# A change to a kernel

A Trainium2 kernel in Tile for eight cores. Each change is traced through the code before it is run; then its result is given, and at the end why.

## The inputs

From the reference program:

~~~python
D_MODEL = 1024
BATCH = 1
SEQ = 1024
DEPTH = 2
N_A = DEPTH // 2
N_B = DEPTH - N_A
HEAD_DIM = 64
N_HEADS = D_MODEL // HEAD_DIM
N_META = 16
BLOCK = 128
PAD = BLOCK - N_META
D_DECAY_LORA = max(32, int(round(1.8 * D_MODEL ** 0.5 / 32)) * 32)
D_AAA_LORA = max(32, int(round(1.8 * D_MODEL ** 0.5 / 32)) * 32)
D_MV_LORA = max(32, int(round(1.3 * D_MODEL ** 0.5 / 32)) * 32)
D_GATE_LORA = max(32, int(round(0.6 * D_MODEL ** 0.8 / 32)) * 32)
D_FF = int(math.ceil(8 * D_MODEL / 3 / 256)) * 256
CONV_WIDTH = 3
GN_EPS = 64e-5
RMS_EPS = 1e-6
kernel_name = "yoco_rwkv7_stickbreaking_hybrid"
~~~

The reference program's inputs, by name, type and shape, before any split over the cores:

~~~text
x: bfloat16 [1, 1024, 1024]
meta_tokens: bfloat16 [16, 1024]
norm_mix_g: bfloat16 [2, 1024]
norm_ffn_g: bfloat16 [2, 1024]
ffn_up: bfloat16 [2, 1024, 5632]
ffn_conv_w: bfloat16 [2, 3, 5632]
ffn_conv_b: bfloat16 [2, 5632]
ffn_down: bfloat16 [2, 2816, 1024]
rw_mix: bfloat16 [1, 6, 1024]
rw_wr: bfloat16 [1, 1024, 1024]
rw_wk: bfloat16 [1, 1024, 1024]
rw_wv: bfloat16 [1, 1024, 1024]
rw_wo: bfloat16 [1, 1024, 1024]
rw_w0: bfloat16 [1, 1024]
rw_w1: bfloat16 [1, 1024, 64]
rw_w2: bfloat16 [1, 64, 1024]
rw_a0: bfloat16 [1, 1024]
rw_a1: bfloat16 [1, 1024, 64]
rw_a2: bfloat16 [1, 64, 1024]
rw_g1: bfloat16 [1, 1024, 160]
rw_g2: bfloat16 [1, 160, 1024]
rw_kk: bfloat16 [1, 1024]
rw_ka: bfloat16 [1, 1024]
rw_rk: bfloat16 [1, 16, 64]
rw_lnx_g: bfloat16 [1, 1024]
rw_lnx_b: bfloat16 [1, 1024]
rw_v0: bfloat16 [0, 1024]
rw_v1: bfloat16 [0, 1024, 32]
rw_v2: bfloat16 [0, 32, 1024]
kv_norm_g: bfloat16 [1024]
sb_wk: bfloat16 [1024, 1024]
sb_wv: bfloat16 [1024, 1024]
sb_wq: bfloat16 [1, 1024, 1024]
sb_wo: bfloat16 [1, 1024, 1024]
final_norm_g: bfloat16 [1024]
~~~

## The kernel

This version passes the check below.

~~~python
from contextlib import ExitStack
import numpy as np
import concourse.bass as bass
from concourse import mybir
from concourse.kernels.custom_comms.mesh import tile_mesh_alltoall_device
from concourse.libnrt import PhysicalAddress, get_dma_mask_from_physical, logical_to_physical_core_id
AF = mybir.ActivationFunctionType
OP = mybir.AluOpType
BF = mybir.dt.bfloat16
HF = mybir.dt.float16
F32 = mybir.dt.float32
G8 = [list(range(8))]
L, D, NM, T, NC_ = 1040, 1024, 16, 130, 8
E0 = T + 4
E1 = T + 2
FF, F2 = 2816, 5632
C = 64
NCH = 17
LP = NCH * C
NPAIR = 9
LN2 = float(np.log(2.0))
GN_EPS, RMS_EPS = 64e-5, 1e-6
def input_shard_spec():
    ax = ("core_a", "core_b", "hbm")
    return {
        "rw_kk": (None, ax),
        "rw_ka": (None, ax),
        "rw_rk": (None, ax, None),
        "rw_lnx_g": (None, ax),
        "rw_lnx_b": (None, ax),
    }
def _consts():
    p = np.arange(128)[:, None]
    c = np.arange(128)[None, :]
    same = (p // 64) == (c // 64)
    ident = (p == c).astype(np.float32)
    pm, cm = p % 64, np.arange(64)[None, :]
    lt, le, gt = ((pm < cm).astype(np.float32), (pm <= cm).astype(np.float32), (pm > cm).astype(np.float32))
    bones = same.astype(np.float32)
    i64 = ((p % 64) == np.arange(64)[None, :]).astype(np.float32)
    nst = -(p > c).astype(np.float32)
    nstc = -(p <= c).astype(np.float32)
    am = (p < c).astype(np.float32)
    parts = dict(ident=ident, mask=np.concatenate([lt, le, lt, le, gt], 1), bones=bones, i64=i64, nst=nst, nstc=nstc, am=am)
    offs, cols, o = {}, [], 0
    for k, v in parts.items():
        offs[k] = (o, v.shape[1])
        cols.append(v)
        o += v.shape[1]
    return np.ascontiguousarray(np.concatenate(cols, 1).astype(np.float16)), offs
def kernel(tc, ins, outs):
    nc = tc.nc
    V, A, P, PE = nc.vector, nc.scalar, nc.gpsimd, nc.tensor
    pid = nc.partition_id()
    s1 = (pid + 7) // 8
    flip = [0]
    def evac(out, in_):
        flip[0] ^= 1
        if flip[0]:
            A.copy(out, in_)
        else:
            V.tensor_copy(out, in_)
    cnp, coff = _consts()
    cdram = nc.inline_tensor(cnp, name="consts")
    cpool = tc.sbuf_pool(name="cpool", bufs=1)
    wpool = tc.sbuf_pool(name="wpool", bufs=12)
    with cpool as cp, wpool as wp:
        def slab_rows(w2d, k0, n=4, gate=None, gate_fn=None):
            t = wp.tile([128, 4, 1024], BF, name="slab", tag="slab")
            if gate is not None:
                (gate_fn or P.tensor_copy)(t[0:1, 0, 0:1], gate)
            nc.sync.dma_start(out=t[:, 0:n, :], in_=w2d[k0 * 128:(k0 + n) * 128, :].rearrange("(k p) n -> p k n", p=128))
            return t
        def slab_cols(w2d, c0, gate=None):
            t = wp.tile([128, 8, 512], BF, name="slabc", tag="slab")
            if gate is not None:
                P.tensor_copy(t[0:1, 0, 0:1], gate)
            nc.sync.dma_start(out=t[:], in_=w2d[:, c0:c0 + 512].rearrange("(k p) n -> p k n", p=128))
            return t
        def two(w2d, gate=None, gate_fn=None):
            return [slab_rows(w2d, 0, gate=gate, gate_fn=gate_fn), slab_rows(w2d, 4)]
        def ksl(slabs, kt, m):
            return slabs[kt // 4][:, kt % 4, m * 128:(m + 1) * 128]
        cst = cp.tile([128, cnp.shape[1]], HF, name="cst")
        A.dma_start(out=cst[:, 0:128], in_=cdram[:, 0:128])
        A.preload_act_table_set("natural_log_exp_and_others")
        def cc(name):
            o, n = coff[name]
            return cst[:, o:o + n]
        ident = cc("ident")
        identb = cp.tile([128, 128], BF, name="identb")
        V.tensor_copy(identb[:], ident)
        ones = cp.tile([128, 128], BF, name="ones")
        V.memset(ones[:], 1.0)
        mb = cp.tile([128, E0], BF, name="mb")
        V.memset(mb[:], 1.0)
        V.memset(mb[:, 0:2], 0.0)
        epsr = cp.tile([128, 1], F32, name="epsr")
        V.memset(epsr[:], RMS_EPS)
        epsg = cp.tile([128, 1], F32, name="epsg")
        V.memset(epsg[:], GN_EPS)
        bkk = cp.tile([128, 1], F32, name="bkk")
        V.memset(bkk[:], 10.0 * LN2)
        H = cp.tile([128, 8, E0], F32, name="H")
        VT = cp.tile([128, 112], F32, name="VT")
        CV = [cp.tile([128, 4, 44], F32, name=f"CV{i}") for i in range(2)]
        YG = cp.tile([128, 4 + LP], HF, name="YG")
        V.memset(YG[:, 0:4], 0.0)
        rstack = ExitStack()
        rp = rstack.enter_context(tc.sbuf_pool(name="rcv", bufs=1))
        rcv = {}
        for nme in "kvrg":
            rcv[nme] = rp.tile([128, LP], HF, name=f"r_{nme}")
            P.memset(rcv[nme][:, L:LP], 0.0)
        rwa = rp.tile([128, 2, LP], HF, name="r_wa")
        P.memset(rwa[:, :, L:LP], 0.0)
        p1stack = ExitStack()
        p1 = p1stack.enter_context(tc.sbuf_pool(name="p1", bufs=1))
        AR = p1.tile([128, 2, LP], BF, name="AR")
        ARc = AR[:].rearrange("p a (c s) -> p a c s", s=C)
        PP = p1.tile([128, NCH, C + 1], F32, name="PP")
        aF = p1.tile([128, NCH, C], HF, name="aF")
        bt = p1.tile([128, NCH, C], BF, name="bt")
        kt = p1.tile([128, NCH, C], BF, name="kt")
        bh = p1.tile([128, NCH, C], HF, name="bh")
        kh = p1.tile([128, NCH, C], HF, name="kh")
        bvb = p1.tile([128, LP], HF, name="bvb")
        SS = p1.tile([128, NCH + 1, C], HF, name="SS")
        ch = lambda t: t[:].rearrange("p (c s) -> p c s", s=C)
        fl = lambda t: t[:].rearrange("p c s -> p (c s)")
        by8 = lambda ap: ap[:, 0:L].rearrange("p (r t) -> p r t", r=8)
        rv = {n: ch(rcv[n]) for n in rcv}
        pieces = [(0, 512), (512, 512), (1024, 64)]
        ET = mybir.EngineType
        with tc.sbuf_pool(name="p0", bufs=1) as sp, tc.psum_pool(name="q0", bufs=8) as pp, tc.manual_schedule(engines={ET.PE, ET.Activation, ET.DVE, ET.SP}):
            def bank(dt=F32):
                return pp.tile([128, 512 if dt is F32 else 1024], dt, name="bk", tag="bk")
            xa = sp.tile([128, 1024], BF, name="xa")
            xm = sp.tile([22, 1024], BF, name="xm")
            offx = nc.s_assert_within(pid * T - 20 * s1, 0, 890, skip_runtime_bounds_check_because="core 0 starts at 0, core 7 at 890")
            xin = ins["x"][0]
            vA = sp.tile([64, 128], BF, name="vA")
            vB = sp.tile([37, 128], BF, name="vB")
            nc.sync.dma_start(out=xa[:], in_=xin[bass.ds(offx, 128), :])
            nc.sync.dma_start(out=xm[0:6, :], in_=xin[bass.ds(offx + 128, 6), :])
            nc.sync.dma_start(out=xm[6:22, :], in_=ins["meta_tokens"][:, :])
            A.dma_start(out=vA[0:16, :], in_=ins["norm_mix_g"][:].flatten().rearrange("(r p) -> r p", p=128))
            A.dma_start(out=vA[16:64, :], in_=ins["rw_mix"][:].flatten().rearrange("(r p) -> r p", p=128))
            w1t = sp.tile([128, 8, 64], BF, name="w1t")
            a1t = sp.tile([128, 8, 64], BF, name="a1t")
            g1t = sp.tile([128, 8, 160], BF, name="g1t")
            w2t = sp.tile([65, 1024], BF, name="w2t")
            a2t = sp.tile([65, 1024], BF, name="a2t")
            g2a = sp.tile([128, 1024], BF, name="g2a")
            g2b = sp.tile([32, 1024], BF, name="g2b")
            nc.sync.dma_start(out=w1t[:], in_=ins["rw_w1"][0].rearrange("(k p) n -> p k n", p=128))
            nc.sync.dma_start(out=a1t[:], in_=ins["rw_a1"][0].rearrange("(k p) n -> p k n", p=128))
            nc.sync.dma_start(out=g1t[:], in_=ins["rw_g1"][0].rearrange("(k p) n -> p k n", p=128))
            nc.sync.dma_start(out=w2t[0:64, :], in_=ins["rw_w2"][0])
            nc.sync.dma_start(out=a2t[0:64, :], in_=ins["rw_a2"][0])
            nc.sync.dma_start(out=w2t[64:65, :], in_=ins["rw_w0"][:])
            nc.sync.dma_start(out=a2t[64:65, :], in_=ins["rw_a0"][:])
            wk = two(ins["rw_wk"][0])
            wr = [slab_rows(ins["rw_wr"][0], 0)]
            nc.sync.dma_start(out=cst[:, 128:], in_=cdram[:, 128:])
            wr.append(slab_rows(ins["rw_wr"][0], 4))
            def vec(nm, r0, n):
                nc.sync.dma_start(out=vB[r0:r0 + n, :], in_=ins[nm][:].flatten().rearrange("(r p) -> r p", p=128))
            for i, nm in enumerate(("rw_kk", "rw_ka", "rw_rk", "rw_lnx_g", "rw_lnx_b")):
                vec(nm, 32 + i, 1)
            wv = [slab_rows(ins["rw_wv"][0], 0)]
            for nm, r0, n in (("norm_ffn_g", 0, 16), ("kv_norm_g", 16, 8), ("final_norm_g", 24, 8)):
                vec(nm, r0, n)
            wv.append(slab_rows(ins["rw_wv"][0], 4))
            nc.sync.dma_start(out=g2a[:], in_=ins["rw_g2"][0, 0:128, :])
            nc.sync.dma_start(out=g2b[:], in_=ins["rw_g2"][0, 128:160, :])
            cvr = sp.tile([88, 2, 2, 128], BF, name="cvr")
            for l in range(2):
                nc.sync.dma_start(out=cvr[:, l, 0, :], in_=ins["ffn_conv_w"][l, 0:2, :].flatten().rearrange("(r p) -> r p", p=128))
                nc.sync.dma_start(out=cvr[0:44, l, 1, :], in_=ins["ffn_conv_w"][l, 2, :].rearrange("(r p) -> r p", p=128))
                nc.sync.dma_start(out=cvr[44:88, l, 1, :], in_=ins["ffn_conv_b"][l, :].rearrange("(r p) -> r p", p=128))
            P.memset(kh[:], 1.0)
            P.memset(kh[:, :, 0:1], 0.0)
            P.memset(SS[:, 0, :], 0.0)
            P.memset(PP[:, :, 0:1], 1.0)
            b = bank(BF)
            PE.transpose(b[:, 0:64], vA[:], identb[0:64, 0:64])
            vt = sp.tile([128, 64], F32, name="vt")
            vtb = sp.tile([128, 64], BF, name="vtb")
            V.tensor_copy(vt[:], b[:, 0:64])
            V.tensor_copy(vtb[:], b[:, 0:64])
            V.tensor_copy(VT[:, 0:16], vt[:, 0:16])
            sq = sp.tile([128, 1024], BF, name="sq")
            ss = sp.tile([128, 2], F32, name="ss")
            V.memset(ss[:], 1.0)
            A.activation(sq[:], xa[:], AF.Square, accum_out=ss[:, 0:1])
            nm_ = sp.tile([22, 1024], HF, name="nm_")
            V.scalar_tensor_tensor(nm_[:], xm[:], 1.0, xm[:], OP.mult, OP.mult, accum_out=ss[0:22, 1:2])
            rs = sp.tile([128, 2], F32, name="rs")
            A.activation(rs[:], ss[:], AF.Ln, scale=1.0 / D, bias=epsr[:])
            A.activation(rs[:], rs[:], AF.Exp, scale=-0.5)
            na = sp.tile([128, 1024], HF, name="na")
            V.tensor_scalar(na[:], xa[:], rs[:, 0:1], None, OP.mult)
            V.tensor_scalar(nm_[:], xm[:], rs[0:22, 1:2], None, OP.mult)
            def vb(i, n, k=8):
                return vtb[:, i:i + k].unsqueeze(2).to_broadcast([128, k, n])
            xpn = sp.tile([128, 8, 154], HF, name="xpn")
            V.memset(xpn[:, :, 0:4], 0.0)
            b2 = bank(HF)
            for k in range(8):
                PE.transpose(b2[:, k * 22:(k + 1) * 22], nm_[:, k * 128:(k + 1) * 128], ident[0:22, 0:22])
            for q in range(2):
                b = bank(HF)
                for k in range(4 * q, 4 * q + 4):
                    PE.transpose(b[:, (k % 4) * 128:(k % 4 + 1) * 128], na[:, k * 128:(k + 1) * 128], ident)
                if q == 0:
                    V.tensor_tensor(xpn[:, 0:4, 20:148], b[:, 0:512].rearrange("p (k t) -> p k t", k=4), vb(0, 128, 4), OP.mult)
                else:
                    for k in range(4, 8):
                        A.activation(xpn[:, k, 20:148], b[:, (k % 4) * 128:(k % 4 + 1) * 128], AF.Copy, scale=vt[:, k:k + 1])
            b2v = b2[:, 0:176].rearrange("p (k t) -> p k t", k=8)
            V.tensor_tensor(xpn[:, :, 148:154], b2v[:, :, 0:6], vb(0, 6), OP.mult)
            V.tensor_tensor(xpn[:, :, 4:20], b2v[:, :, 6:22], vb(0, 16), OP.mult)
            off = 20 * s1
            ng = sp.tile([128, 8, T], HF, name="ng")
            dx = sp.tile([128, 8, T], HF, name="dx")
            V.tensor_copy(ng[:], xpn[:, :, bass.ds(off + 4, T)])
            V.tensor_tensor(dx[:], xpn[:, :, bass.ds(off + 3, T)], ng[:], OP.subtract)
            def mix_tile():
                return sp.tile([128, 8, T], HF, name="mx", tag="mx", bufs=4)
            def mixed_v(i):
                m = mix_tile()
                for k in range(8):
                    V.scalar_tensor_tensor(m[:, k, :], dx[:, k, :], vt[:, 16 + 8 * i + k:17 + 8 * i + k], ng[:, k, :], OP.mult, OP.add)
                return m
            def mixed_a(i):
                m = mix_tile()
                for k in range(8):
                    A.activation(m[:, k, :], dx[:, k, :], AF.Copy, scale=vt[:, 16 + 8 * i + k:17 + 8 * i + k])
                V.tensor_tensor(m[:], m[:], ng[:], OP.add)
                return m
            def mixed_p(i):
                m = mix_tile()
                P.tensor_tensor(m[:], dx[:], vb(16 + 8 * i, T), OP.mult)
                P.tensor_tensor(m[:], m[:], ng[:], OP.add)
                return m
            sndt = [wp.tile([128, 4096], HF, name="slabh", tag="slab") for _ in range(2)]
            snd = {}
            swa = sndt[0][:, 0:16 * T].rearrange("p (a k t) -> p a k t", k=8, a=2)
            for i, nme in enumerate("krvg"):
                o = 16 * T if i == 0 else (i - 1) * 8 * T
                snd[nme] = sndt[1 if i else 0][:, o:o + 8 * T].rearrange("p (k t) -> p k t", k=8)
            def a2a(nme):
                tile_mesh_alltoall_device(tc, by8(rcv[nme]), snd[nme], replica_groups=G8)
            xg = mixed_p(5)
            xw = mixed_v(1)
            xaa = mixed_a(4)
            b = bank()
            for k in range(8):
                PE.matmul(b[0:64, 0:T], w1t[:, k, :], xw[:, k, :], start=(k == 0), stop=(k == 7))
            b2 = bank()
            for k in range(8):
                PE.matmul(b2[0:64, 0:T], a1t[:, k, :], xaa[:, k, :], start=(k == 0), stop=(k == 7))
            tw = sp.tile([65, T], HF, name="tw")
            ta = sp.tile([65, T], HF, name="ta")
            V.memset(tw[64:65, :], 1.0)
            V.memset(ta[64:65, :], 1.0)
            A.activation(tw[0:64, :], b[0:64, 0:T], AF.Tanh)
            A.copy(ta[0:64, :], b2[0:64, 0:T])
            xk = mixed_v(2)
            for ia, (nme, w2, tt, sc) in enumerate((("w", w2t, tw, -0.5 * float(np.exp(-0.5))), ("a", a2t, ta, -0.5))):
                tmp = sp.tile([128, 8, T], F32, name="tmp", bufs=2)
                for g in range(3):
                    m0, n = 3 * g, min(3, 8 - 3 * g)
                    b = bank()
                    for j in range(n):
                        PE.matmul(b[:, j * T:(j + 1) * T], w2[:, (m0 + j) * 128:(m0 + j + 1) * 128], tt[:], start=True, stop=True)
                    A.activation(tmp[:, m0:m0 + n, :], b[:, 0:n * T].rearrange("p (m t) -> p m t", m=n), AF.Tanh, scale=0.5)
                V.tensor_scalar(swa[:, ia], tmp[:], sc, sc, OP.mult, OP.add)
            tile_mesh_alltoall_device(tc, rwa[:, :, 0:L].rearrange("p a (r t) -> p a r t", r=8), swa, "R P a S F -> S P a R F", replica_groups=G8)
            b = bank()
            for k in range(8):
                PE.matmul(b[:, 0:T], g1t[:, k, 0:128], xg[:, k, :], start=(k == 0), stop=(k == 7))
            b2 = bank()
            for k in range(8):
                PE.matmul(b2[0:32, 0:T], g1t[:, k, 128:160], xg[:, k, :], start=(k == 0), stop=(k == 7))
            tg1 = sp.tile([128, T], HF, name="tg1")
            tg2 = sp.tile([32, T], HF, name="tg2")
            A.activation(tg1[:], b[:, 0:T], AF.Tanh, scale=0.5)
            A.activation(tg2[:], b2[0:32, 0:T], AF.Tanh, scale=0.5)
            A.preload_act_table_set("natural_log_exp_and_others")
            P.tensor_scalar(tg1[:], tg1[:], 0.5, 0.5, OP.mult, OP.add)
            P.tensor_scalar(tg2[:], tg2[:], 0.5, 0.5, OP.mult, OP.add)
            xr = mixed_p(0)
            xv = mixed_v(3)
            def proj(dst, slabs, src, g0=0, g1=3):
                for g in range(g0, g1):
                    m0, n = 3 * g, min(3, 8 - 3 * g)
                    b = bank()
                    for j in range(n):
                        for k in range(8):
                            PE.matmul(b[:, j * T:(j + 1) * T], ksl(slabs, k, m0 + j), src[:, k, :], start=(k == 0), stop=(k == 7))
                    evac(dst[:, m0:m0 + n, :], b[:, 0:n * T].rearrange("p (m t) -> p m t", m=n))
            proj(snd["k"], wk, xk)
            a2a("k")
            xpr = sp.tile([128, 8, 154], BF, name="xpr")
            P.memset(xpr[:, :, 0:4], 0.0)
            b = bank(BF)
            for k in range(8):
                PE.transpose(b[:, k * 128:(k + 1) * 128], xa[:, k * 128:(k + 1) * 128], identb[:])
            b2 = bank(BF)
            for k in range(8):
                PE.transpose(b2[:, k * 22:(k + 1) * 22], xm[:, k * 128:(k + 1) * 128], identb[0:22, 0:22])
            A.copy(xpr[:, :, 20:148], b[:].rearrange("p (k t) -> p k t", k=8))
            b2v = b2[:, 0:176].rearrange("p (k t) -> p k t", k=8)
            A.copy(xpr[:, :, 148:154], b2v[:, :, 0:6])
            A.copy(xpr[:, :, 4:20], b2v[:, :, 6:22])
            P.tensor_copy(H[:], xpr[:, :, bass.ds(off, E0)])
            b = bank(BF)
            PE.transpose(b[:, 0:37], vB[:], identb[0:37, 0:37])
            V.tensor_copy(VT[:, 16:53], b[:, 0:37])
            kkv, kav, rkv, lgv, lbv = (VT[:, 48 + i:49 + i] for i in range(5))
            cum = wp.tile([128, 2048], F32, name="slabf", tag="slab")[:, 0:LP]
            Pinv = wp.tile([128, 2048], F32, name="slabf", tag="slab")[:, 0:LP].rearrange("p (c s) -> p c s", s=C)
            rn = wp.tile([128, 2048], F32, name="slabf", tag="slab")[:, 0:LP]
            hb = wp.tile([128, 4096], HF, name="slabh", tag="slab")
            kknf, nbf = (hb[:, i * LP:(i + 1) * LP] for i in (1, 2))
            V.memset(nbf[:, L:LP], 0.0)
            Ph, kkn, nb = (hb[:, i * LP:(i + 1) * LP].rearrange("p (c s) -> p c s", s=C) for i in range(3))
            cumc = cum.rearrange("p (c s) -> p c s", s=C)
            V.tensor_tensor_scan(cum, fl(kh), rwa[:, 0, :], 0.0, OP.mult, OP.add)
            A.activation(PP[:, :, 1:C + 1], cumc, AF.Exp)
            A.activation(Pinv, cumc, AF.Exp, scale=-1.0)
            kam = sp.tile([128, 2], F32, name="kam")
            V.tensor_scalar(kam[:, 0:1], kav, -1.0, None, OP.mult)
            V.tensor_scalar(kam[:, 1:2], kav, -1.0, 1.0, OP.mult, OP.add)
            t1 = aF
            V.tensor_scalar(by8(fl(t1)), by8(rwa[:, 1, :]), kam[:, 0:1], kam[:, 1:2], OP.mult, OP.add)
            proj(snd["r"], wr, xr)
            a2a("r")
            k2 = sp.tile([128, NCH, C], HF, name="k2")
            V.memset(fl(k2)[:, L:LP], 0.0)
            V.tensor_tensor(by8(fl(k2)), by8(rcv["k"]), by8(fl(t1)), OP.mult)
            ksq = bt
            A.activation(fl(ksq), rcv["k"][:], AF.Square, scale=kkv)
            V.tensor_tensor(Ph, Pinv, PP[:, :, C:C + 1].to_broadcast([128, NCH, C]), OP.mult)
            proj(snd["v"], wv, xv, 0, 1)
            for o, n in pieces:
                b = bank()
                PE.matmul(b[:, 0:n], cc("bones"), fl(ksq)[:, o:o + n], start=True, stop=True)
                V.tensor_scalar(rn[:, o:o + n], b[:, 0:n], 1e-24, float(2.0 ** 20), OP.max, OP.mult)
            A.activation(rn, rn, AF.Ln)
            A.activation(rn, rn, AF.Exp, scale=-0.5, bias=bkk[:])
            P.tensor_tensor(kh[:], k2[:], Ph, OP.mult)
            V.tensor_tensor(kt[:], k2[:], Pinv, OP.mult)
            proj(snd["v"], wv, xv, 1, 3)
            a2a("v")
            V.scalar_tensor_tensor(kkn.rearrange("p c s -> p (c s)"), rcv["k"][:], kkv, rn, OP.mult, OP.mult)
            V.tensor_tensor(by8(nbf), by8(kknf), by8(rwa[:, 1, :]), OP.mult)
            V.tensor_tensor(aF[:], kkn, PP[:, :, 0:C], OP.mult)
            V.tensor_tensor(bt[:], nb, Pinv, OP.mult)
            A.copy(ARc[:, 0], aF[:])
            P.tensor_tensor(bh[:], nb, Ph, OP.mult)
            for g in range(3):
                m0, n = 3 * g, min(3, 8 - 3 * g)
                b = bank()
                for j in range(n):
                    PE.matmul(b[:, j * T:(j + 1) * T], g2a[:, (m0 + j) * 128:(m0 + j + 1) * 128], tg1[:], start=True, stop=False)
                    PE.matmul(b[:, j * T:(j + 1) * T], g2b[:, (m0 + j) * 128:(m0 + j + 1) * 128], tg2[:], start=False, stop=True)
                A.copy(snd["g"][:, m0:m0 + n, :], b[:, 0:n * T].rearrange("p (m t) -> p m t", m=n))
            a2a("g")
            V.tensor_tensor(ARc[:, 1], rv["r"], PP[:, :, 1:C + 1], OP.mult)
            for l in range(2):
                b = bank(BF)
                PE.transpose(b[:, 0:88], cvr[:, l, 0, :], identb[0:88, 0:88])
                PE.transpose(b[:, 88:176], cvr[:, l, 1, :], identb[0:88, 0:88])
                A.copy(CV[l][:], b[:, 0:176].rearrange("p (a m) -> p a m", a=4))
            P.tensor_tensor(ch(bvb), rv["r"], k2[:], OP.mult)
            brk = p1.tile([128, 128], HF, name="brk")
            V.tensor_scalar(brk[:], cc("bones"), rkv, None, OP.mult)
            mones = p1.tile([128, 128], HF, name="mones")
            V.tensor_scalar(mones[:], cc("bones"), 1.0 / 64, None, OP.mult)
            wo0 = two(ins["rw_wo"][0], rcv["v"][0:1, 0:1], A.copy)
        with ExitStack():
            np_ = [128] * 8 + [64]
            flat = lambda t: t[:].rearrange("p c s -> p (c s)")
            btf, ktf, bhf, khf, aFf = flat(bt), flat(kt), flat(bh), flat(kh), flat(aF)
            with tc.sbuf_pool(name="p1b", bufs=5) as st, tc.psum_pool(name="q1b", bufs=8) as pp:
                def b1(dt=F32):
                    return pp.tile([128, 512 if dt is F32 else 1024], dt, name="b1", tag="b1")
                load = {"A": 0.0, "V": 0.0}
                def ev(out, in_, cols):
                    ca, cv = load["A"] + cols * 0.83 + 60, load["V"] + cols * 1.04 + 65
                    if ca <= cv:
                        load["A"] = ca
                        A.copy(out, in_)
                    else:
                        load["V"] = cv
                        V.tensor_copy(out, in_)
                def mm(out, l, r, start=False):
                    PE.matmul(out, l, r, start=start, stop=True, skip_group_check=True)
                hsl = [slice(64 * h, 64 * h + 64) for h in range(2)]
                def scan_chunk(c, QG):
                    j = c % 2
                    b = b1()
                    for h in range(2):
                        mm(b[hsl[h], 0:64], ident[hsl[h], hsl[h]], QG[hsl[h], j, 2, :], True)
                    for h in range(2):
                        mm(b[hsl[h], 0:64], QG[hsl[h], j, 0, :], SS[hsl[h], c, :])
                    V.scalar_tensor_tensor(SS[:, c + 1, :], SS[:, c, :], PP[:, c, C:C + 1], b[:, 0:64], OP.mult, OP.add)
                    load["V"] += 200
                def finish(g, y):
                    o, n = ((0, 512), (512, 384), (896, 192))[g]
                    mu = b1()
                    PE.matmul(mu[:, 0:n], mones[:], y[:, 0:n], start=True, stop=True)
                    V.tensor_tensor(y[:, 0:n], y[:, 0:n], mu[:, 0:n], OP.subtract)
                    y2 = st.tile([128, 512], BF, name="y2", bufs=1)
                    A.activation(y2[:, 0:n], y[:, 0:n], AF.Square)
                    yield
                    bb = b1()
                    PE.matmul(bb[:, 0:n], brk[:], bvb[:, o:o + n], start=True, stop=True)
                    bo = st.tile([128, 512], HF, name="bo", bufs=1)
                    V.tensor_tensor(bo[:, 0:n], bb[:, 0:n], rcv["v"][:, o:o + n], OP.mult)
                    va = b1()
                    PE.matmul(va[:, 0:n], mones[:], y2[:, 0:n], start=True, stop=True)
                    rs2 = st.tile([128, 512], F32, name="rs2", bufs=1)
                    A.activation(rs2[:, 0:n], va[:, 0:n], AF.Ln, bias=epsg[:])
                    rs3 = st.tile([128, 512], HF, name="rs3", bufs=1)
                    A.activation(rs3[:, 0:n], rs2[:, 0:n], AF.Exp, scale=-0.5)
                    yield
                    V.scalar_tensor_tensor(y[:, 0:n], y[:, 0:n], lgv, rs3[:, 0:n], OP.mult, OP.mult)
                    V.scalar_tensor_tensor(y[:, 0:n], bo[:, 0:n], lbv, y[:, 0:n], OP.add, OP.add)
                    P.tensor_tensor(YG[:, 4 + o:4 + o + n], y[:, 0:n], rcv["g"][:, o:o + n], OP.mult)
                ys = [None] * 3
                def pair(p):
                    n = np_[p]
                    t0 = 128 * p
                    nch = n // 64
                    cd = [(c, d) for d in range(2) for c in range(nch)]
                    MK = st.tile([128, 2, 5, 64], HF, name="MK", bufs=9)
                    for d in range(2):
                        b = b1()
                        bv = b[:, 0:320].rearrange("p (a t) -> p a t", a=5)
                        for o in (0, 2, 4):
                            for c in range(nch):
                                hs = hsl[c ^ d]
                                tt = slice(t0 + 64 * c, t0 + 64 * c + 64)
                                if o < 4:
                                    mm(bv[hsl[c], o:o + 2, :], (ktf if o else btf)[hs, tt], AR[hs, :, tt], o == 0)
                                else:
                                    mm(bv[hsl[c], 4, :], AR[hs, 0, tt], btf[hs, tt])
                        V.tensor_tensor(MK[0:n, d], bv[0:n], cc("mask")[0:n].rearrange("p (a t) -> p a t", a=5), OP.mult)
                    load["V"] += 800
                    yield
                    TM = st.tile([128, 4, 128], HF, name="TM", bufs=9)
                    b = b1(HF)
                    for i, src in enumerate((rcv["v"][:, t0:t0 + n], aFf[:, t0:t0 + n], bhf[:, t0:t0 + n], khf[:, t0:t0 + n])):
                        PE.transpose(b[0:n, i * 128:(i + 1) * 128], src, ident)
                    ev(TM[0:n], b[0:n, 0:512].rearrange("p (a c) -> p a c", a=4), 512)
                    def np_tile():
                        b = b1()
                        return b[:, 0:384].rearrange("p (h a t) -> p h a t", h=2, a=3), st.tile([128, 2, 3, 64], HF, name="NP", bufs=16)
                    bv, cur = np_tile()
                    for c, d in cd:
                        mm(bv[hsl[c], d, 0, :], MK[hsl[c], d, 0, :], MK[hsl[c], d, 4, :], d == 0)
                    for c, d in cd:
                        mm(bv[hsl[c], d, 1, :], MK[hsl[c], d, 4, :], MK[hsl[c], d, 0, :])
                    for c in range(nch):
                        mm(bv[hsl[c], :, 2, :], ident[hsl[c], hsl[c]], MK[hsl[c], :, 0, :])
                    for c in range(nch):
                        mm(bv[hsl[c], :, 2, :], ident[hsl[c], hsl[c]], cc("i64")[hsl[c]].unsqueeze(1).to_broadcast([64, 2, 64]))
                    ev(cur[0:n], bv[0:n], 384)
                    yield
                    for it in range(1, 5):
                        bv, nxt = np_tile()
                        last = it == 4
                        for c, d in cd:
                            mm(bv[hsl[c], d, 1 if last else 0, :], cur[hsl[c], d, 1, :], cur[hsl[c], d, 0, :], d == 0)
                        lo = 2 if last else 1
                        for c, d in cd:
                            mm(bv[hsl[c], d, lo:3, :], cur[hsl[c], d, 0, :], cur[hsl[c], d, lo:3, :])
                        for c in range(nch):
                            mm(bv[hsl[c], :, 2, :], ident[hsl[c], hsl[c]], cur[hsl[c], :, 2, :])
                        lo = 1 if last else 0
                        ev(nxt[0:n, :, lo:3, :], bv[0:n, :, lo:3, :], 128 * (3 - lo))
                        cur = nxt
                        yield
                    b = b1()
                    bv = b[:, 0:256].rearrange("p (a h t) -> p a h t", a=2, h=2)
                    TX = st.tile([128, 2, 2, 64], HF, name="TX", bufs=6)
                    UW = st.tile([128, 2, 128], HF, name="UW", bufs=6)
                    QG = st.tile([128, 2, 4, 64], HF, name="QG", bufs=9)
                    for c, d in cd:
                        mm(bv[hsl[c], 0, d, :], cur[hsl[c], d, 1, :], cur[hsl[c], d, 2, :], d == 0)
                    for c in range(nch):
                        mm(bv[hsl[c], 0], ident[hsl[c], hsl[c]], cur[hsl[c], :, 2, :])
                    for c, d in cd:
                        mm(bv[hsl[c], 1, d, :], MK[hsl[c], d, 2, :], TM[hsl[c], 0, hsl[c ^ d]])
                    ev(TX[0:n], bv[0:n], 256)
                    yield
                    b = b1()
                    bv = b[:, 0:256].rearrange("p (h a t) -> p h a t", h=2, a=2)
                    for c, d in cd:
                        mm(bv[hsl[c], d, 0, :], TX[hsl[c], 0, d, :], TX[hsl[c], 1, d, :], d == 0)
                    for c, d in cd:
                        mm(bv[hsl[c], d, 1, :], TX[hsl[c], 0, d, :], TM[hsl[c], 1, hsl[c ^ d]])
                    ev(UW[0:n].rearrange("p h (a t) -> p h a t", a=2), bv[0:n], 256)
                    yield
                    bc = [b1() for _ in range(nch)]
                    for i in range(6):
                        if nch == 1 and i in (0, 2, 3):
                            continue
                        for d in range(2):
                            for c in range(nch):
                                hs, rs_ = hsl[c ^ d], hsl[c]
                                U, W = UW[rs_, d, 0:64], UW[rs_, d, 64:128]
                                TMi = lambda a: TM[rs_, a, hs]
                                l, r, o = ((W, TMi(2), 0), (W, MK[rs_, d, 1, :], 1), (TMi(2), U, 2), (TMi(3), TMi(0), 2), (U, MK[rs_, d, 1, :], 3), (TMi(0), MK[rs_, d, 3, :], 3))[i]
                                mm(bc[c][hs, 64 * o:64 * o + 64], l, r, i == 0 or (nch == 1 and i == 1))
                    for c in range(nch):
                        if nch == 2:
                            ev(QG[:, c].rearrange("p a t -> p (a t)"), bc[c][:, 0:256], 256)
                        else:
                            for o in (1, 3):
                                ev(QG[:, c, o, :], bc[c][:, 64 * o:64 * o + 64], 64)
                    yield
                    ready[p] = post(p, n, nch, QG)
                def post(p, n, nch, QG):
                    for c in range(2 * p, min(2 * p + nch, NCH - 1)):
                        scan_chunk(c, QG)
                        yield
                    g = 0 if p < 4 else 1 if p < 7 else 2
                    if ys[g] is None:
                        ys[g] = st.tile([128, 512], HF, name="ysb", bufs=3)
                    b = b1()
                    o = (p - (0, 4, 7)[g]) * 128
                    for j in range(nch):
                        tt = slice(128 * p + 64 * j, 128 * p + 64 * j + 64)
                        for h in range(2):
                            mm(b[hsl[h], 64 * j:64 * j + 64], SS[hsl[h], 2 * p + j, :], QG[hsl[h], j, 1, :], j == 0)
                        for h in range(2):
                            mm(b[hsl[h], 64 * j:64 * j + 64], SS[hsl[h], 2 * p + j, :], AR[hsl[h], 1, tt])
                    V.tensor_tensor(ys[g][:, o:o + n].rearrange("p (a t) -> p a t", t=64), b[:, 0:n].rearrange("p (a t) -> p a t", t=64), QG[:, 0:nch, 3, :], OP.add)
                    load["V"] += 200
                    if p in (3, 6, 8):
                        yield
                        yield from finish(g, ys[g])
                ready = {}
                order = [0, 1, 2, 3, 4, 5, 6, 7, 8]
                live, tick, done, tail = [], 0, 0, []
                while live or order or done < NPAIR or tail:
                    if order:
                        live.append(pair(order.pop(0)))
                    tick += 1
                    for gen in list(live):
                        if next(gen, "end") == "end":
                            live.remove(gen)
                    if done in ready and len(tail) < 3:
                        tail.append(ready.pop(done))
                        done += 1
                    for gen in list(tail):
                        if next(gen, "end") == "end":
                            tail.remove(gen)
        p1stack.close()
        rstack.close()
        def a2a_tokens(sp, bank, src_ap, ne, name):
            snd = sp.tile([128, 8, ne], HF, name="snd" + name)
            V.tensor_copy(snd[:], src_ap)
            wb = bank()
            for _ in range(9):
                PE.matmul(wb[:, 0:3 * ne], ones[:], snd[:, 0:3, :], start=True, stop=True)
            r = sp.tile([128, 8, ne], HF, name="rcv" + name)
            tile_mesh_alltoall_device(tc, r[:], snd[:], replica_groups=G8)
            return r
        def windows(buf, start, ne):
            a = buf[:, start:start + ne].unsqueeze(1).to_broadcast([128, 8, ne])
            return bass.AP(a.tensor, a.offset, [a.ap[0], [T, 8], [1, ne]])
        def add_proj(sp, bank, slabs, src, hv, ne):
            for g in range(3):
                m0, n = 3 * g, min(3, 8 - 3 * g)
                b = bank()
                for j in range(n):
                    for k in range(8):
                        PE.matmul(b[:, j * ne:(j + 1) * ne], ksl(slabs, k, m0 + j), src[:, k, :], start=(k == 0), stop=(k == 7))
                V.tensor_tensor(hv[:, m0:m0 + n, :], hv[:, m0:m0 + n, :], b[:, 0:n * ne].rearrange("p (m t) -> p m t", m=n), OP.add)
        def rstd(sp, bank, hv, ne, warm=0):
            b = bank()
            sq = sp.tile([128, 8, E0], BF, name="sqn")
            for k0, k1 in ((0, 3), (3, 6), (6, 8)):
                A.activation(sq[:, k0:k1, 0:ne], hv[:, k0:k1, :], AF.Square)
                for k in range(k0, k1):
                    PE.matmul(b[:, 0:ne], ones[:], sq[:, k, 0:ne], start=(k == 0), stop=(k == 7))
            wb = bank()
            for _ in range(warm):
                PE.matmul(wb[:, 0:3 * ne], ones[:], sq[:, 0:3, 0:ne], start=True, stop=True)
            r = sp.tile([128, E0], F32, name="rstd")
            A.activation(r[:, 0:ne], b[:, 0:ne], AF.Ln, scale=1.0 / D, bias=epsr[:])
            A.activation(r[:, 0:ne], r[:, 0:ne], AF.Exp, scale=-0.5)
            return r
        def prescaled(sp, hv, gi, ne, name):
            t = sp.tile([128, 8, ne], F32, name=name)
            for k in range(8):
                V.tensor_scalar(t[:, k, :], hv[:, k, :], VT[:, gi + k:gi + k + 1], None, OP.mult)
            return t
        def normed(out, hg, r, ne):
            for k in (0, 2, 4, 6):
                V.tensor_tensor(out[:, k:k + 2, :], hg[:, k:k + 2, :], r[:, 0:ne].unsqueeze(1).to_broadcast([128, 2, ne]), OP.mult)
        fw = {}
        def ffn_loads(lay, n0=0, n1=17, gate=None):
            up, dn = ins["ffn_up"][lay], ins["ffn_down"][lay]
            cb, dsl = fw.setdefault(lay, ({}, {}))
            for n, i in list(enumerate((0, 5, 6, "d0", 1, 7, "d1", 2, 8, "d2", 3, 9, "d3", 4, 10, "d4", "d5")))[n0:n1]:
                gt = gate if n < 10 else None
                if isinstance(i, int):
                    cb[i] = slab_cols(up, 512 * i, gt)
                else:
                    j = int(i[1])
                    dsl[j] = slab_rows(dn, 4 * j, min(4, 22 - 4 * j), gate=gt)
        def ffn(lay, hv, ne, mask, extra=None):
            no = ne - 2
            if lay == 0:
                ffn_loads(0)
            cb, dsl = fw[lay]
            if extra is not None:
                extra()
            with tc.sbuf_pool(name="ff", bufs=1) as sp, tc.psum_pool(name="fq", bufs=5) as pp, tc.manual_schedule(engines={mybir.EngineType.Activation}):
                def bank():
                    return pp.tile([128, 512], F32, name="bk", tag="bk")
                hg = prescaled(sp, hv, 16 + 8 * lay, ne, "hg")
                r = rstd(sp, bank, hv, ne, 5)
                A.preload_act_table_set("silu_and_others")
                if mask is not None:
                    V.tensor_tensor(r[:, 0:ne], r[:, 0:ne], mask, OP.mult)
                hn = sp.tile([128, 8, ne], HF, name="hn")
                normed(hn, hg, r, ne)
                act = sp.tile([128, 22, no], HF, name="act")
                acc = [pp.tile([128, 512], F32, name=f"acc{i}", bufs=1) for i in range(3)]
                w = CV[lay]
                pre = {}
                early = (0, 22, 1, 23)
                for m in early:
                    pre[m] = bank()
                for k in range(8):
                    for m in early:
                        PE.matmul(pre[m][:, 0:ne], cb[m // 4][:, k, (m % 4) * 128:(m % 4) * 128 + 128], hn[:, k, :], start=(k == 0), stop=(k == 7))
                def conv(m):
                    b = pre[m] if m in pre else bank()
                    for k in range(0 if m not in pre else 8, 8):
                        PE.matmul(b[:, 0:ne], cb[m // 4][:, k, (m % 4) * 128:(m % 4) * 128 + 128], hn[:, k, :], start=(k == 0), stop=(k == 7))
                    t = sp.tile([128, no], F32, name="cv", bufs=8)
                    A.activation(t[:], b[:, 2:ne], AF.Identity, scale=w[:, 2, m:m + 1], bias=w[:, 3, m:m + 1])
                    V.scalar_tensor_tensor(t[:], b[:, 1:ne - 1], w[:, 1, m:m + 1], t[:], OP.mult, OP.add)
                    V.scalar_tensor_tensor(t[:], b[:, 0:no], w[:, 0, m:m + 1], t[:], OP.mult, OP.add)
                    return t
                def gated(i, tg, tv):
                    sg = sp.tile([128, no], F32, name="sg", bufs=4)
                    A.activation(sg[:], tg[:], AF.Silu)
                    V.tensor_tensor(act[:, i, :], sg[:], tv[:], OP.mult)
                def down(i):
                    for m in range(8):
                        PE.matmul(acc[m // 3][:, (m % 3) * no:(m % 3) * no + no], dsl[i // 4][:, i % 4, m * 128:(m + 1) * 128], act[:, i, :], start=(i == 0 and m % 3 == 0), stop=(i == 21), skip_group_check=True)
                hist = []
                for i in range(22):
                    tg = conv(i)
                    tv = conv(22 + i)
                    hist.append((i, tg, tv))
                    if i >= 1:
                        gated(*hist[i - 1])
                    if i >= 3:
                        down(i - 3)
                gated(*hist[21])
                A.preload_act_table_set("natural_log_exp_and_others")
                for i in range(19, 22):
                    down(i)
                ho = hv[:, :, 2:ne]
                for g in range(3):
                    n = min(3, 8 - 3 * g)
                    V.tensor_tensor(ho[:, 3 * g:3 * g + n, :], ho[:, 3 * g:3 * g + n, :], acc[g][:, 0:n * no].rearrange("p (m t) -> p m t", m=n), OP.add)
            return ho
        with tc.sbuf_pool(name="w0", bufs=1) as sp, tc.psum_pool(name="w0q", bufs=4) as pp:
            bank = lambda: pp.tile([128, 512], F32, name="bk", tag="bk")
            yr = a2a_tokens(sp, bank, windows(YG, 0, E0), E0, "y")
            add_proj(sp, bank, wo0, yr, H, E0)
        rstack = ExitStack()
        rp = rstack.enter_context(tc.sbuf_pool(name="rcv1", bufs=1))
        rkq = rp.tile([128, 2, L], HF, name="r1_kq")
        rcv = {"v": rp.tile([128, L], HF, name="r1_v"), "k": rkq[:, 0, :], "q": rkq[:, 1, :]}
        OG = rp.tile([128, 2 + L], HF, name="OG")
        V.memset(OG[:, 0:2], 0.0)
        wstack = ExitStack()
        wp2 = wstack.enter_context(tc.sbuf_pool(name="wpool2", bufs=1))
        wsb = {}
        def load_qkv():
            for n, w in (("k", ins["sb_wk"]), ("q", ins["sb_wq"][0]), ("v", ins["sb_wv"])):
                wsb[n] = []
                for i in range(2):
                    t = wp2.tile([128, 4, 1024], BF, name=f"w2_{n}{i}")
                    P.tensor_copy(t[0:1, 0, 0:1], H[0:1, 7, 0:1])
                    nc.sync.dma_start(out=t[:], in_=w[i * 512:(i + 1) * 512, :].rearrange("(k p) n -> p k n", p=128))
                    wsb[n].append(t)
        h2 = ffn(0, H, E0, None, load_qkv)
        wo1 = two(ins["sb_wo"][0])
        with tc.sbuf_pool(name="qk", bufs=1) as sp, tc.psum_pool(name="qkp", bufs=4) as pp, tc.manual_schedule(engines={mybir.EngineType.Activation}):
            bank = lambda: pp.tile([128, 512], F32, name="bk", tag="bk")
            ho = h2[:, :, 2:E1]
            hgk = prescaled(sp, ho, 32, T, "hgk")
            hgq = prescaled(sp, ho, 8, T, "hgq")
            r = rstd(sp, bank, ho, T, 5)
            A.preload_act_table_set("softplus")
            skq = sp.tile([128, 2, 8, T], HF, name="skq")
            xkv = sp.tile([128, 8, T], HF, name="xkv")
            xq = sp.tile([128, 8, T], HF, name="xq")
            normed(xkv, hgk, r, T)
            normed(xq, hgq, r, T)
            for nme, src in (("k", xkv), ("q", xq), ("v", xkv)):
                dst = sp.tile([128, 8, T], HF, name="s1v") if nme == "v" else skq[:, "kq".index(nme)]
                for g in range(3):
                    m0, n = 3 * g, min(3, 8 - 3 * g)
                    b = bank()
                    for j in range(n):
                        for k in range(8):
                            PE.matmul(b[:, j * T:(j + 1) * T], ksl(wsb[nme], k, m0 + j), src[:, k, :], start=(k == 0), stop=(k == 7))
                    bv = b[:, 0:n * T].rearrange("p (m t) -> p m t", m=n)
                    if nme == "q":
                        A.mul(dst[:, m0:m0 + n, :], bv, 0.125)
                    else:
                        evac(dst[:, m0:m0 + n, :], bv)
                if nme == "q":
                    tile_mesh_alltoall_device(tc, rkq[:].rearrange("p a (r t) -> p a r t", r=8), skq[:], "R P a S F -> S P a R F", replica_groups=G8)
                elif nme == "v":
                    tile_mesh_alltoall_device(tc, rcv["v"][:].rearrange("p (r t) -> p r t", r=8), dst[:], replica_groups=G8)
        wstack.close()
        ffn_loads(1, 0, 17, rcv["v"][0:1, 0:1])
        groups = [(0, 384), (384, 384), (768, 272)]
        with tc.sbuf_pool(name="at", bufs=1) as sp, tc.psum_pool(name="atq", bufs=3) as pp, tc.manual_schedule(engines={mybir.EngineType.Activation}):
            vtok = sp.tile([128, 9, 128], HF, name="vtok")
            for g in range(2):
                ks = range(8 * g, min(9, 8 * g + 8))
                b = pp.tile([128, 1024], HF, name="O", bufs=2)
                for k in ks:
                    n = min(128, L - 128 * k)
                    PE.transpose(b[0:n, (k % 8) * 128:(k % 8) * 128 + 128], rcv["v"][:, 128 * k:128 * k + n], ident)
                n = 128 if g == 0 else 16
                V.tensor_copy(vtok[0:n, ks[0]:ks[-1] + 1, :], b[0:n, 0:128 * len(ks)].rearrange("p (k c) -> p k c", c=128))
            am2 = cc("am").unsqueeze(1).to_broadcast([128, 2, 128])
            units = {}
            for q0, qn in groups:
                for kb in range((q0 + qn - 1) // 128, -1, -1):
                    kn = min(128, L - 128 * kb)
                    qs = max(q0, 128 * kb)
                    n = q0 + qn - qs
                    diag = 128 * kb >= q0
                    dn_ = min(128, n)
                    z = pp.tile([128, 2, 512], F32, name="z2")
                    for h in range(2):
                        hs = slice(64 * h, 64 * h + 64)
                        PE.matmul(z[0:kn, h, 0:n], rcv["k"][hs, 128 * kb:128 * kb + kn], rcv["q"][hs, qs:qs + n], start=True, stop=True)
                    ls = sp.tile([128, 2, n], HF, name=f"ls{q0}_{kb}")
                    sb_ = sp.tile([128, 2, n], HF, name=f"sb{q0}_{kb}")
                    if (q0, kb) in ((384, 1), (768, 5), (768, 3), (768, 1)):
                        A.activation(sb_[0:kn], z[0:kn, :, 0:n], AF.Softplus)
                        A.activation(ls[0:kn], z[0:kn, :, 0:n], AF.Softplus, scale=-1.0)
                        units[q0, kb] = (kn, qs, n, diag, dn_, ls, sb_)
                        continue
                    s32 = sp.tile([128, 2, 384], F32, name="s32", bufs=3)
                    A.activation(s32[0:kn, :, 0:n], z[0:kn, :, 0:n], AF.Softplus)
                    V.tensor_tensor(ls[0:kn], s32[0:kn, :, 0:n], z[0:kn, :, 0:n], OP.subtract)
                    if diag:
                        P.tensor_tensor(sb_[0:kn, :, 0:dn_], s32[0:kn, :, 0:dn_], am2[0:kn, :, 0:dn_], OP.mult)
                        if n > dn_:
                            P.tensor_copy(sb_[0:kn, :, dn_:n], s32[0:kn, :, dn_:n])
                    else:
                        P.tensor_copy(sb_[0:kn], s32[0:kn, :, 0:n])
                    units[q0, kb] = (kn, qs, n, diag, dn_, ls, sb_)
            A.preload_act_table_set("natural_log_exp_and_others")
            state = []
            for q0, qn in groups:
                state.append(dict(q0=q0, qn=qn, kbs=list(range((q0 + qn - 1) // 128, -1, -1)), first=True))
            def step(sd):
                q0, qn = sd["q0"], sd["qn"]
                if sd["first"]:
                    sd["D"] = pp.tile([128, 2, 512], F32, name="z2")
                    sd["O"] = pp.tile([128, 512], F32, name="O", bufs=2)
                kb = sd["kbs"].pop(0)
                kn, qs, n, diag, dn_, ls, sb_ = units[q0, kb]
                Dt, O = sd["D"], sd["O"]
                c0 = qs - q0
                for h in range(2):
                    PE.matmul(Dt[:, h, c0:qn], cc("nst")[0:kn, :], sb_[0:kn, h, :], start=sd["first"], stop=True, skip_group_check=True)
                e = sp.tile([128, 2, 384], F32, name="e", bufs=3)
                V.tensor_tensor(e[0:kn, :, 0:n], Dt[0:kn, :, c0:qn], ls[0:kn], OP.subtract)
                if kb > 0:
                    for h in range(2):
                        PE.matmul(Dt[:, h, c0:qn], cc("nstc")[0:kn, :], sb_[0:kn, h, :], start=False, stop=True, skip_group_check=True)
                wt = sp.tile([128, 2, 384], HF, name="wt", bufs=3)
                A.activation(wt[0:kn, :, 0:n], e[0:kn, :, 0:n], AF.Exp)
                if diag:
                    P.tensor_tensor(wt[0:kn, :, 0:dn_], wt[0:kn, :, 0:dn_], am2[0:kn, :, 0:dn_], OP.mult)
                for h in range(2):
                    hs = slice(64 * h, 64 * h + 64)
                    PE.matmul(O[hs, c0:qn], vtok[0:kn, kb, hs], wt[0:kn, h, 0:n], start=sd["first"], stop=True, skip_group_check=True)
                sd["first"] = False
                if not sd["kbs"]:
                    evac(OG[:, 2 + q0:2 + q0 + qn], O[:, 0:qn])
                    return False
                return True
            live = [state[2], state[1]]
            rest = [state[0]]
            while live:
                nl = []
                for sd in live:
                    if step(sd):
                        nl.append(sd)
                    elif rest:
                        nl.append(rest.pop(0))
                live = nl
        with tc.sbuf_pool(name="w1", bufs=1) as sp, tc.psum_pool(name="w1q", bufs=4) as pp:
            bank = lambda: pp.tile([128, 512], F32, name="bk", tag="bk")
            orr = a2a_tokens(sp, bank, windows(OG, 0, E1), E1, "o")
            add_proj(sp, bank, wo1, orr, h2, E1)
        rstack.close()
        mb1 = cp.tile([128, E1], BF, name="mb1")
        V.tensor_copy(mb1[:], mb[:, bass.ds(2 * s1, E1)])
        gp = tc.sbuf_pool(name="gather", bufs=1)
        ga = gp.__enter__().tile([65, 8, 2, 1024], BF, name="ga")
        P.memset(ga[:], 0.0)
        h4 = ffn(1, h2, E1, mb1[:])
        with tc.sbuf_pool(name="fin", bufs=1) as sp, tc.psum_pool(name="finq", bufs=4) as pp:
            bank = lambda dt=F32: pp.tile([128, 512 if dt is F32 else 1024], dt, name="bk", tag="bk")
            hgf = prescaled(sp, h4, 40, T, "hgf")
            r = rstd(sp, bank, h4, T)
            fn = sp.tile([128, 8, T], BF, name="fn")
            normed(fn, hgf, r, T)
            om = sp.tile([65, 2, 1024], BF, name="om")
            b, b2 = bank(BF), bank(BF)
            for k in range(8):
                PE.transpose(b[0:65, k * 128:(k + 1) * 128], fn[:, k, 0:65], identb[:])
                PE.transpose(b2[0:65, k * 128:(k + 1) * 128], fn[:, k, 65:130], identb[:])
            V.tensor_copy(om[:, 0, :], b[0:65, :])
            A.copy(om[:, 1, :], b2[0:65, :])
            with tc.collective(replica_groups=G8, shared_outs=[ga[:]], sems=1) as col:
                (arrived,) = col.sems
                for arm in tc.SwitchCoreId([mybir.EngineType.Pool]):
                    me = arm.logical % 8
                    phys = [logical_to_physical_core_id(arm.logical - me + i, arm.node_id_4) for i in range(8)]
                    if me:
                        dst = PhysicalAddress.from_phys(phys[0], node_id=arm.node_id_4)
                        col.remote_dma(ga[:, me], om[:], remote_sem=arrived, pid=dst.pnc, routing_id=dst.rid, dma_engine_mask=get_dma_mask_from_physical(phys[me], phys[0]))
                    else:
                        col.wait_entry_barrier(synchronizes=[ga[:]])
                        col.wait_inc(arrived, sum(bin(get_dma_mask_from_physical(q, phys[0])).count("1") for q in phys[1:]), acquire=[ga[:]])
            out = outs[0][0]
            nc.sync.dma_start(out=out[0:49, :], in_=om[16:65, 0, :])
            nc.sync.dma_start(out=out[49:114, :], in_=om[:, 1, :])
            for r_ in range(1, 8):
                (nc.sync if r_ % 2 else A).dma_start(out=out[130 * r_ - 16:130 * r_ + 114, :].rearrange("(a p) f -> p a f", a=2), in_=ga[:, r_])
        gp.__exit__(None, None, None)
~~~

## The check

Each version is built for the chip and then run in the instruction-level simulator with its race detector on. The run must end, and the outputs must be finite and agree with the reference within bounds. A version can fail by a data race, a semaphore race, a deadlock, NaN or inf, wrong values, a read of memory that it has not written, or a refusal by the build. The simulator fills memory that was never written with NaN and refuses most reads of bytes that still belong to an earlier tile. Tile gives a tile its slot at its first write; tiles of one tag take their slots in the order in which the code first writes them, while other ready work may be reordered; a deadlock over slots is found when the kernel is built.

## Change 1, to the kernel above

~~~diff
--- before.py
+++ after.py
@@ -385,7 +385,7 @@
             np_ = [128] * 8 + [64]
             flat = lambda t: t[:].rearrange("p c s -> p (c s)")
             btf, ktf, bhf, khf, aFf = flat(bt), flat(kt), flat(bh), flat(kh), flat(aF)
-            with tc.sbuf_pool(name="p1b", bufs=5) as st, tc.psum_pool(name="q1b", bufs=8) as pp:
+            with tc.sbuf_pool(name="p1b", bufs=5) as st, tc.psum_pool(name="q1b", bufs=8) as pp, tc.manual_schedule(engines={ET.PE, ET.Activation, ET.DVE}):
                 def b1(dt=F32):
                     return pp.tile([128, 512 if dt is F32 else 1024], dt, name="b1", tag="b1")
                 load = {"A": 0.0, "V": 0.0}
@@ -549,18 +549,18 @@
                 order = [0, 1, 2, 3, 4, 5, 6, 7, 8]
                 live, tick, done, tail = [], 0, 0, []
                 while live or order or done < NPAIR or tail:
-                    if order:
+                    if order and tick % 2 == 0:
                         live.append(pair(order.pop(0)))
                     tick += 1
+                    for gen in list(tail):
+                        if next(gen, "end") == "end":
+                            tail.remove(gen)
                     for gen in list(live):
                         if next(gen, "end") == "end":
                             live.remove(gen)
                     if done in ready and len(tail) < 3:
                         tail.append(ready.pop(done))
                         done += 1
-                    for gen in list(tail):
-                        if next(gen, "end") == "end":
-                            tail.remove(gen)
         p1stack.close()
         rstack.close()
         def a2a_tokens(sp, bank, src_ap, ne, name):
~~~

### Trace

1. The hunks, in order.
 - Pool line: `tc.manual_schedule(engines={ET.PE, ET.Activation, ET.DVE})` is added around pools `p1b` and `q1b`. Those three engines now keep program order there. Tiles, tags and sizes are unchanged.
 - Driver: `if order and tick % 2 == 0` starts a pair on every second tick.
 - Driver: the tail loop moves ahead of the live loop and ahead of the append. This touches the order of `SS`, `QG`, `ys`, `YG`, and the tags `y2`, `bo`, `rs2`, `rs3`, `b1`.

2. Names and operands. `ET = mybir.EngineType` is bound before the `p0` block in the same function, so it exists here. No instruction gets a new operand or shape, and `ev` still chooses only between `A.copy` and `V.tensor_copy`, so no legality question arises.

3. Does the driver end? `tick` starts at 0 and rises every trip, so pair p starts at tick 2p: pair 0 at 0, pair 4 at 8, pair 8 at 16. A pair yields after MK, the first NP, four NP rounds, TX, UW and QG, which is nine yields. Its tenth `next` sets `ready[p]`, at tick 2p+9. The append follows the live loop in that tick, so `post(p)` first runs at 2p+10. Pair 8 is appended at tick 25 and makes `done` 9. `order`, `live` and `tail` then empty, and the loop exits.

4. Can a scan read `SS[:, c, :]` before the code writes it? `post(p)` runs chunk 2p at tick 2p+10, chunk 2p+1 at 2p+11, and its output matmuls at 2p+12. `post(p+1)` begins at 2p+12 with chunk 2p+2, whose state came from the previous tick. First trip: chunk 0 at tick 10 reads the zeros of `P.memset(SS[:, 0, :], 0.0)`. Middle: `post(4)` does chunks 8 and 9 at 18 and 19, after chunk 7 at 17. Last: `post(8)` has an empty range(16, 16), so at tick 26 it reads `SS[:, 16, :]`, which chunk 15 wrote at tick 25. Every read follows its write.

5. Does `QG` come before its use? It is filled in the ninth step, before `ready[p] = post(...)`. Running the tail first only delays the use to the next tick.

6. Is `ys[g]` complete at `finish`? Group 0 takes pairs 0–3, whose outputs come at 12, 14, 16 and 18; its finish runs at 19, 20, 21. Group 1's outputs come at 20, 22, 24, and its finish at 25–27. For group 2, pairs 7 and 8 both write at tick 26; post 7 stands ahead of post 8 in `tail` and allocates the tile. Finish runs at 27–29 over 192 columns, namely 128 from pair 7 and 64 from pair 8. Complete.

7. Single-slot tiles across yields. Suspicion: do finishes 1 and 2 overlap at tick 27 and block each other under program order? Finish 1 writes `y2` at 25, reads it at 26, and reads `bo` and `rs3` at 27. Finish 2 writes `y2` at 27 and `bo`, `rs3` at 28. Each reuse comes after the last reader in the code, so the in-order queues can advance.

8. PSUM slots with PE, ACT and DVE in order. No `b1` bank lives across a yield: each is evacuated in its own step, and the most held at once is the two of `bc` (`mu` is read before `bb` is written, `bb` before `va`). With eight slots, the tile eight back has had its last reader earlier in the program. Waits point backwards, and no cycle forms. The pool's YG multiply is off the list but only reads `y` and `rcv["g"]`; `ysb` has three slots for three groups.

9. SBUF rings. MK, TM and QG have nine slots for nine pairs, never reused. NP is live in steps 2 to 7; with two-tick spacing at most three pairs are in them, so far fewer than 16 are held. TX and UW are each read in the next step, with six slots.

10. PSUM accumulation. The matmuls inside a step keep their order. In `scan_chunk` both identity matmuls start their halves before either adds; each half is two quadrants, and the Trainium skill's PSUM page clears bits per bank and quadrant. In `bc`, i == 0 starts both halves, or i == 1 when `nch == 1`. No group shares a bank with another generator's.

11. ACT functions here are copy, Square, Ln and Exp. The earlier `A.preload_act_table_set("natural_log_exp_and_others")` leaves a set holding both exp and ln, which the Trainium skill's ScalarE page confirms; relu, copy and similar fillers are in every set. Fixed ACT order needs no switch.

12. At entry, ordered engines wait for `q0` banks and for the all-to-all into `rcv["v"]` (and `g` via Pool). All their sends were issued in the `p0` block, ahead of anything here, so no wait points forward.

13. Forecast: a pass. The riskiest access is `post(8)` reading `SS[:, 16, :]` at tick 26, closed by `scan_chunk(15)` at tick 25; next is the reuse of one-slot `y2` at tick 27, closed by its read at 26. What remains is unseen behaviour of the manual scheduler.

Verdict before the run: it passes the check (chance of passing: 90 in 100).

### Result

The version passed the check.

## Why change 1 passed

A near version deadlocked:

~~~text
concourse.bass_interp.DeadlockException: Deadlock detected!
Tile slabc_2359 (needed by I-2360, InstDMACopy from kernel.py::78) is waiting for a slot of tag 'slab' of pool 'wpool' (bufs=12); all of that tag's slots are held by slab_2345, slab_2351, slab_2357, slab_736, slab_739, slabc_2339, slabc_2341, slabc_2343, slabc_2347, slabc_2349, slabc_2353, slabc_2355.
Tile bo_2213 (needed by I-2214, InstTensorTensor from kernel.py::423) is waiting for a slot of tag 'bo' (without tag= or offset=, a tile's tag is its name) of pool 'p1b' (bufs=1); all of that tag's slots are held by bo_2203.
[cut]
~~~

From that version to this one:

~~~diff
--- before.py
+++ after.py
@@ -550,5 +550,5 @@
                 live, tick, done, tail = [], 0, 0, []
                 while live or order or done < NPAIR or tail:
-                    if order:
+                    if order and tick % 2 == 0:
                         live.append(pair(order.pop(0)))
                     tick += 1
~~~

The place where this could most easily have broken is `bo = st.tile([128, 512], HF, name="bo", bufs=1)` in `finish`. DVE writes `bo` before one yield and reads it after, and `ET.DVE` in `tc.manual_schedule` fixes that order.

`if order and tick % 2 == 0` puts the last two finishes two trips apart, so that they share only trip 27. Pair p starts at trip 2p and its `post` first runs at 2p+10. Group 1 finishes at trips 25, 26, 27 and group 2 at 27, 28, 29. `bo` is written at 26 and read at 27, then written again at 28.

The near version starts a pair on every trip. By the `len(tail) < 3` limit, `post(6)` runs from trip 17 and `post(8)` from 19, so both finishes run at 20, 21, 22. At 21 the second `bo` write stands on DVE ahead of the first `bo` read at 22. The write needs the slot that the read frees, and the read is queued behind the write. That matches `bo_2213` waiting on `bo_2203`; the message does not name the groups, but group 0 reads its `bo` at 18, before group 1 writes at 21, so they are groups 2 and 1. The `slabc_2359` wait is likely a consequence. The rule comes from the code and the message: one slot, and an in-order engine whose later reader must free it.

On a chip. No chip run of this version is shown, and a pass in the simulator leaves that open.

The trace in hindsight. The forecast was right. Step 7 decided it: its trips 25 to 29 and the reuse of `y2`, `bo` and `rs3` recount correctly, and the near version's message confirms that `bo` was the tile at risk. Step 13 ranks `SS[:, 16, :]` first; the near run points to `bo` instead.

Step 8 is false in "only reads `y` and `rcv["g"]`": that Pool multiply also writes `YG[:, 4 + o:4 + o + n]`. This does not touch its slot argument.

Step 11 cites the set for exp and ln. Step 12 rests on the unprinted all-to-all helper. The pass settles, for the simulator, the doubts left about slots and entry waits.

To carry over. When a change fixes engine order over interleaved generators, list the trips at which each single-slot tile is written and last read. Check that no second generator's write comes before the first one's last read on that same in-order engine.
